# A change to a kernel

A Trainium2 kernel in raw Bass. Each change is traced through the code before it is run; then its result is given, and at the end why.

## The inputs

From the reference program:

~~~python
D_MODEL = 2048
BATCH = 1
SEQ = 256
DEPTH = 1
CHUNK = 64
N_MEM = 256
POOL_WINDOWS = (2, 4, 8, 16)
POOL_GROUPS = len(POOL_WINDOWS)
POOL_WIDTH = D_MODEL
POOL_GROUP_DIM = POOL_WIDTH // POOL_GROUPS
SSD_EXPAND = 2
SSD_INNER = SSD_EXPAND * D_MODEL
SSD_HEAD_DIM = 64
SSD_HEADS = SSD_INNER // SSD_HEAD_DIM
SSD_GROUPS = 8
SSD_STATE = 128
SSD_CONV = 4
SSD_CONV_DIM = SSD_INNER + 2 * SSD_GROUPS * SSD_STATE
N_BRANCH = 2
IN_COLS = POOL_WIDTH + SSD_INNER + SSD_CONV_DIM + SSD_HEADS + N_BRANCH * D_MODEL
X_HEADS = 4
X_HEAD_DIM = 128
X_WIDTH = X_HEADS * X_HEAD_DIM
D_FF = 5632
EPS = 1e-6
kernel_name = "hybrid_pool_ssd_macaron_sandwich_block"
~~~

The reference program's inputs, by name, type and shape:

~~~text
x: float32 [1, 256, 2048]
mem: float32 [1, 256, 2048]
ffn1_pre_g: float32 [1, 2048]
ffn1_w1: float32 [1, 2048, 5632]
ffn1_w3: float32 [1, 2048, 5632]
ffn1_w2: float32 [1, 5632, 2048]
ffn1_post_g: float32 [1, 2048]
mix_pre_g: float32 [1, 2048]
w_in: float32 [1, 2048, 16448]
b_gate: float32 [1, 4096]
pool_w: float32 [1, 4, 512, 512]
pool_scale: float32 [1, 2048]
w_pool_out: float32 [1, 2048, 2048]
conv_w: float32 [1, 4, 6144]
conv_b: float32 [1, 6144]
dt_bias: float32 [1, 64]
a_log: float32 [1, 64]
d_skip: float32 [1, 64]
ssd_norm_g: float32 [1, 4096]
w_ssd_out: float32 [1, 4096, 2048]
w_mix_out: float32 [1, 2048, 2048]
mix_post_g: float32 [1, 2048]
xattn_pre_g: float32 [1, 2048]
mem_norm_g: float32 [1, 2048]
w_q: float32 [1, 2048, 512]
w_k: float32 [1, 2048, 512]
w_v: float32 [1, 2048, 512]
w_xo: float32 [1, 512, 2048]
xattn_post_g: float32 [1, 2048]
ffn2_pre_g: float32 [1, 2048]
ffn2_w1: float32 [1, 2048, 5632]
ffn2_w3: float32 [1, 2048, 5632]
ffn2_w2: float32 [1, 5632, 2048]
ffn2_post_g: float32 [1, 2048]
~~~

## The kernel

This version passes the check below. Parts that the changes do not touch are left out, as marked.

~~~python
from contextlib import ExitStack
import concourse.bass as bass
from concourse import mybir
ALU = mybir.AluOpType
ACT = mybir.ActivationFunctionType
F32 = mybir.dt.float32
F32R = mybir.dt.float32r
BF16 = mybir.dt.bfloat16
AX = mybir.AxisListType
P = 128
RING = 4
AHEAD = 3
CK = 2
# ... lines 14 to 21 left out
def hybrid_block(nc, x, mem, ffn1_pre_g, ffn1_w1, ffn1_w3, ffn1_w2, ffn1_post_g, mix_pre_g, w_in, b_gate,
# ... lines 23 to 26 left out
    _, S, D = x.shape
    DFF = ffn1_w1.shape[2]
    INNER = w_ssd_out.shape[1]
    CONV = conv_w.shape[2]
    HEADS = dt_bias.shape[1]
    GROUPS = (CONV - INNER) // 2 // P
    HPG = HEADS // GROUPS
    T = S // P
    KD = D // P
    M = NCOL // P
    NJ = D // NCOL
    NP = DFF // NCOL
    CD = KD // CK
    CF = DFF // P // CK
    CI = INNER // P // CK
    CX = NCOL // P // CK
# ... lines 43 to 87 left out
    def slot(name):
        return jobs[name][0] % 2
# ... lines 90 to 112 left out
    def use(k, name):
        return areas[k].index(name) + 1
    split_kinds = ("pre0", "pre1", "pre2", "pre3", "hidden", "merged", "mem")
    splits = {k: [n for n in areas[k] if isinstance(n, tuple) and n[0] in split_kinds] for k in (0, 1)}
    def high_use(k, name):
        return sum(1 if n[0] in ("hidden", "merged") else 2 for n in splits[k][:splits[k].index(name) + 1])
    def pre_use(k, name):
        return [n for n in splits[k] if n[0][:3] == "pre"].index(name) + 1
    with ExitStack() as ctx:
# ... lines 122 to 124 left out
        wh = at("wh", 16, [P, RING, CK, NCOL], F32R)
        wl = at("wl", 32, [P, RING, CK, NCOL], F32R)
        res = at("res", 48, [P, T, D])
        uh = at("uh", 64, [P, KD, S], F32R)
        ul = at("ul", 80, [P, KD, S], F32R)
        hidh = at("hidh", 96, [P, DFF // P, S], F32R)
        hidl = at("hidl", 140, [P, DFF // P, S], F32R)
# ... lines 132 to 156 left out
        E = at("E", 140, [P, HPG, 2 * P])
# ... lines 158 to 192 left out
        V = at("V", 148, [P, T, NCOL])
# ... lines 194 to 196 left out
        oh = at("oh", 172, [P, M, S], F32R)
        ol = at("ol", 176, [P, M, S], F32R)
        smax = at("smax", 180, [P, 4, T * X_HEADS])
        row_bc = at("row_bc", 200, [P, 2, NCOL])
        d_bc = at("d_bc", 204, [P, HEADS])
        ident = at("ident", 204.5, [P, P])
        tri = at("tri", 205, [P, P])
        cols = at("cols", 205.5, [P, 368])
        stat = at("stat", 206.9375, [P, 32])
        ssq_job = stat[:, 0:8].rearrange("p (t j) -> p t j", t=T)
# ... lines 207 to 213 stand in the diff
            return [(0, q) for q in range(a)] + [(1, 0), (1, 1)] + late + [(1, 2), (1, 3)]
        def updated(n, t, q):
            return updates_before(n) + halves_order(n).index((t, q)) + 1
        def updates_before(n):
            return sum(UPDATES[b] for b in UPDATES if b < n)
        def squares_before(n):
            return n * T
        G_COL = {"pre0": 0, "pre1": KD, "pre2": 2 * KD, "pre3": 3 * KD, "mem": 4 * KD}
        PS_COL, NG_COL, CW_COL, CB_COL = 5 * KD, 6 * KD, 8 * KD, 8 * KD + 192
        J = ctx.enter_context(nc.psum_tensor("J", [P, 2, T, NCOL], F32))
        A = ctx.enter_context(nc.psum_tensor("A", [P, 2, T, NCOL], F32))
        def tok(s):
            return J[:, s]
# ... lines 227 to 231 left out
        def sem(name):
            return ctx.enter_context(nc.semaphore(name))
        loaded = [sem(f"loaded{i}") for i in range(RING)]
        high = sem("high")
        low = sem("low")
        panels = sem("panels")
        used = sem("used")
        evacuated = [sem("evacuated0"), sem("evacuated1")]
        row_loaded = [sem("row_loaded0"), sem("row_loaded1")]
        t_ready = [sem("t_ready0"), sem("t_ready1")]
        t_high = [sem("t_high0"), sem("t_high1")]
        t_moved = [sem("t_moved0"), sem("t_moved1")]
# ... lines 244 to 249 stand in the diff
        rows_loaded = sem("rows_loaded")
        ident_loaded = sem("ident_loaded")
        consts_loaded = sem("consts_loaded")
        cols_ready = sem("cols_ready")
        job_squares = sem("job_squares")
        res_ready = sem("res_ready")
# ... lines 256 to 329 left out
        def act_moves(name):
            return 128 * (SHARED_MOVES.index(name) + 1)
# ... lines 332 to 337 left out
            return x.rearrange("p k (a n) -> p k a n", n=32)
        def by_block(x, t):
            return x.rearrange("p k (a t n) -> p k t a n", t=T, n=32)[:, :, t]
        def hraw_blocks(t):
            return by_block(hraw[:], t)
        def squares_of(name):
# ... lines 344 to 349 stand in the diff
        def panel(w, k, col):
            return w[k * CK * P:(k + 1) * CK * P, col].rearrange("(k p) n -> p k n", p=P)
        C1 = D + INNER
        C3 = C1 + CONV + HEADS
        W_IN = w_in[0]
        block = ctx.enter_context(nc.Block())
        @block.sync
        def _(sp):
            chunk = [0]
            def load(src, i=None, per=0, view=None, top=False):
                c = chunk[0]
                r = c % RING
                if i is not None or c >= RING:
                    sp.wait_ge(low, lin(c - RING + 1, i, per))
# ... lines 364 to 372 left out
            def load_x(k):
                xs = x[0].rearrange("(t p) d -> p t d", p=P)
                if k == 0:
                    c = slice(0, NCOL // 2)
                    sp.dma_start(res[:, :, c], xs[:, :, c]).then_inc(x_first, 16)
                elif k in (1, 2, 4, 5):
                    q = {1: 0, 2: 1, 4: 2, 5: 3}[k]
                    c = slice(q * NCOL + (NCOL // 2 if q == 0 else 0), (q + 1) * NCOL)
                    sp.dma_start(res[:, :, c], xs[:, :, c]).then_inc(x_loaded[q], 16)
# ... lines 382 to 439 left out
            for n in range(UPDATES[4]):
                t = 0 if n < 2 else 1
                c = slice(n * D // 2, (n + 1) * D // 2) if n < 2 else slice((n - 2) * NCOL, (n - 1) * NCOL)
                sp.wait_ge(res_ready, updates_before(4) + n + 1)
                sp.dma_start(out[0, t * P:(t + 1) * P, c], res[:, t, c]).then_inc(stored, 16)
            sp.wait_ge(stored, 16 * UPDATES[4])
        @block.gpsimd
        def _(pool):
# ... lines 448 to 485 left out
            pool.wait_ge(used, end(("down", 0, NJ - 1)))
# ... lines 487 to 494 left out
            pool.wait_ge(t_moved[1], use(1, "csT"))
# ... lines 496 to 511 left out
            for g in range(GROUPS):
# ... lines 513 to 515 left out
                if g < GROUPS - 1:
                    pool.wait_ge(seg_ready, g + 1)
                    pool.wait_ge(conv_done, CONVS.index(("x", 0)) + g + 1)
# ... lines 519 to 529 left out
            pool.wait_ge(used, end(("ssd_out", NJ - 1)))
# ... lines 531 to 545 left out
        def _(pe):
            chunk = [0]
            def take(i=None, per=0):
                c = chunk[0]
                pe.wait_ge(high, lin(c + 1, i, per))
                pe.wait_ge(low, lin(c + 1, i, per))
# ... lines 552 to 557 left out
            def token_chunks(name, xh, xl, ks, last_k, i=None, per=0, before=None):
                o = tok(slot(name))
                for k in ks:
                    if before is not None:
                        before(k)
                    r = take(i, per)
                    for kk in range(CK):
                        for t in range(T):
                            a, b = xh[:, k * CK + kk, t * P:(t + 1) * P], xl[:, k * CK + kk, t * P:(t + 1) * P]
                            nc.tensor.matmul(o[:, t], b, wh[:, r, kk], start=(k == 0 and kk == 0), stop=False)
                            nc.tensor.matmul(o[:, t], a, wh[:, r, kk], start=False, stop=False)
# ... lines 569 to 575 stand in the diff
                    for k, r in held:
                        for kk in range(CK):
                            a, b = xh[:, k * CK + kk, t * P:(t + 1) * P], xl[:, k * CK + kk, t * P:(t + 1) * P]
                            nc.tensor.matmul(o[:, t], b, wh[:, r, kk], start=(k == 0 and kk == 0), stop=False)
                            nc.tensor.matmul(o[:, t], a, wh[:, r, kk], start=False, stop=False)
# ... lines 581 to 586 stand in the diff
                o = feat(slot(name))
                for k in ks:
                    if before is not None:
                        before(k)
                    r = take(i, per)
                    for kk in range(CK):
                        a, b = xh[:, k * CK + kk], xl[:, k * CK + kk]
                        for m in range(M):
                            h, l = wh[:, r, kk, m * P:(m + 1) * P], wl[:, r, kk, m * P:(m + 1) * P]
                            nc.tensor.matmul(o[:, m], h, b, start=(k == 0 and kk == 0 and m % 2 == 0), stop=False,
                                             skip_group_check=True)
                            nc.tensor.matmul(o[:, m], h, a, start=False, stop=False, skip_group_check=True)
                            mm = nc.tensor.matmul(o[:, m], l, a, start=False,
                                                  stop=(k == last_k and kk == CK - 1), skip_group_check=True)
                    mm.then_inc(used, 1)
            def claim_area(k, name, i=None, per=1):
                n = use(k, name) - 1
                if n >= 1:
                    pe.wait_ge(t_moved[k], lin(n, i, per))
            def fill(o, src, n):
                for _ in range(n):
                    nc.tensor.matmul(o, src[:], src[:], start=True, stop=True)
            def pass_chunk(name, n, k, order, feature=False, after_first=lambda: None):
                c = chunk[0]
                r = c % RING
                chunk[0] += 1
                q = k // 2
                a, area_name = q % 2, (f"pre{n}", q)
                pe.wait_ge(high, c + 1)
                pe.wait_ge(t_high[a], high_use(a, area_name) - 1 + k % 2)
                for p, which in enumerate(order):
                    if which == "low_x" and k % 2 == 0:
                        pe.wait_ge(half_low[a], pre_use(a, area_name))
                    elif which == "low_x":
                        pe.wait_ge(t_moved[a], use(a, area_name))
                    elif which == "low_w":
                        pe.wait_ge(low, c + 1)
                    xs = ul if which == "low_x" else uh
                    ws = wl if which == "low_w" else wh
                    for kk in range(CK):
                        begin = k == 0 and kk == 0 and p == 0
                        if feature:
                            for m in range(M):
                                mm = nc.tensor.matmul(feat(slot(name))[:, m], ws[:, r, kk, m * P:(m + 1) * P], xs[:, k * CK + kk],
                                                      start=(begin and m % 2 == 0), stop=False, skip_group_check=True)
                        else:
                            for t in range(T):
                                mm = nc.tensor.matmul(tok(slot(name))[:, t], xs[:, k * CK + kk, t * P:(t + 1) * P], ws[:, r, kk],
                                                      start=begin, stop=False)
                    if p == 0:
                        after_first()
                mm.then_inc(used, 1)
            W_FIRST = ("high", "low_w", "low_x")
            X_FIRST = ("high", "low_x", "low_w")
            def turn(k, src):
                o = area(k)
                for m in range(M):
                    for t in range(T):
                        tr = nc.tensor.transpose(o[:, m, t * P:(t + 1) * P], src[:, t, m * P:(m + 1) * P], ident[:])
                tr.then_inc(t_ready[k], 1)
            def turn_res(n, qs):
                for q in qs:
                    if n == 0:
                        pe.wait_ge(x_loaded[q], 16)
                    else:
                        pe.wait_ge(res_ready, updates_before(n) + T * (q + 1))
                    claim_area(q % 2, (f"pre{n}", q))
                    turn(q % 2, res[:, :, q * NCOL:(q + 1) * NCOL])
            def turn_half(n, t, q):
                pe.wait_ge(res_ready, updated(n, t, q))
                if t == 0:
                    claim_area(q % 2, (f"pre{n}", q))
                for m in range(M):
                    c = slice(q * NCOL + m * P, q * NCOL + (m + 1) * P)
# ... lines 661 to 666 stand in the diff
                    for t in range(T):
# ... lines 668 to 681 stand in the diff
                pass_chunk(name, n, 2, X_FIRST, feature)
                pass_chunk(name, n, 3, X_FIRST, feature)
            def pre_wait(n):
                def before(k):
                    if k % 2 == 0:
                        q = k // 2
                        pe.wait_ge(t_moved[q % 2], use(q % 2, (f"pre{n}", q)))
                return before
            def turn_rows():
                pe.wait_ge(rows_loaded, 16 * 9)
                widths = (P, 96, 96, 48)
                for n, wd in enumerate(widths):
                    tr = nc.tensor.transpose(J[:, 1, 0, sum(widths[:n]):sum(widths[:n + 1])], rows[0:wd, n, :], ident[0:wd, 0:wd])
                tr.then_inc(cols_ready, 1)
            def ffn(f):
# ... lines 697 to 700 left out
                def pair(i=None):
# ... lines 702 to 704 left out
                    before = pre_wait(n) if i is None else None
# ... lines 706 to 722 left out
                pair()
                with pe.Fori(1, NP) as j:
                    pair(j)
                pe.wait_ge(hid_low, turned_before(f + 1))
                chunk[0] = first(("down", f, 0))
                for j in range(NJ):
                    name = ("down", f, j)
                    claim(name)
                    token_chunks(name, hidh, hidl, range(2), CF - 1)
                    if j == 0:
                        turn_hidden()
                    token_chunks(name, hidh, hidl, range(2, CF - 3), CF - 1)
                    pe.wait_ge(t_moved[0], use(0, ("hidden", f, NP - 1)))
# ... lines 736 to 742 stand in the diff
            pe.wait_ge(ident_loaded, 16)
            pe.wait_ge(first_row_loaded, 16)
            nc.tensor.transpose(J[:, 0, 0, 0:KD], rows[0:KD, 0, :], ident[0:KD, 0:KD]).then_inc(cols_ready, 1)
            fill(J[:, 1, 1, 0:P], ident, 2)
            turn_x_half(0)
            fill(J[:, 1, 1, 0:P], ident, 5)
            turn_x_half(1)
            fill(J[:, 1, 1, 0:P], ident, 1)
# ... lines 751 to 754 left out
            token_chunks("pin0", uh, ul, range(4, 7), CD - 1, before=pre_wait(1))
            pe.wait_ge(normed, 2)
            claim_area(0, "rbc")
            nc.tensor.matmul(A[:, 0, 0, 0:S], ones[:], diag[:].rearrange("p t n -> p (t n)"), start=True, stop=True).then_inc(t_ready[0], 1)
            token_chunks("pin0", uh, ul, range(7, CD), CD - 1, before=pre_wait(1))
# ... lines 760 to 764 left out
            for k in range(KD):
                nc.tensor.matmul(o, wdh[:, k], ul[:, k], start=(k == 0), stop=False)
                nc.tensor.matmul(o, wdh[:, k], uh[:, k], start=False, stop=False)
                mm = nc.tensor.matmul(o, wdl[:, k], uh[:, k], start=False, stop=(k == KD - 1))
            mm.then_inc(used, 1)
# ... lines 770 to 779 left out
            for t in range(T):
                tr = nc.tensor.transpose(A[:, 1, 0, t * HEADS:(t + 1) * HEADS], dt_rows[:, t * P:(t + 1) * P], ident[0:HEADS, 0:HEADS])
            tr.then_inc(t_ready[1], 1)
# ... lines 783 to 788 left out
            nc.tensor.matmul(A[:, 1, 1, 0:HEADS], upper[:], small[:, AV], start=True, stop=True).then_inc(t_ready[1], 1)
            token_chunks("pin1", uh, ul, range(7, CD), CD - 1)
            claim_area(1, "csT")
            nc.tensor.transpose(A[:, 1, 0, 0:P], small[:, CS:CS + T].rearrange("p t h -> p (t h)"), ident[:]).then_inc(t_ready[1], 1)
# ... lines 793 to 806 left out
            def cb(half, pair):
                pe.wait_ge(bc_silu, 2 * half + 2)
                claim_area(1, ("cb", 2 * half + pair))
                for q in range(2):
                    m = 2 * pair + q
                    nc.tensor.matmul(A[:, 1, q, 0:S], bT[:, m, 0:P], cT[:, m, :], start=True, stop=True)
                    mm = nc.tensor.matmul(A[:, 1, q, S:S + P], bT[:, m, P:S], cT[:, m, P:S], start=True, stop=True)
                mm.then_inc(t_ready[1], 1)
# ... lines 815 to 821 left out
            def ssd(i=None):
                pe.wait_ge(w_ready, lin(GROUPS, i, 1) if i is None else i)
                pe.wait_ge(xdt_ready, lin(GROUPS, i, 1) if i is None else i)
                pe.wait_ge(t_moved[0], use(0, ("mid", GROUPS - 1)) - 1 if i is None else lin(use(0, ("mid", 0)) - 3, i, 2))
                nc.tensor.matmul(A[:, 0, 0], mid[:], Xrem[:], start=True, stop=True).then_inc(t_ready[0], 1)
                pe.wait_ge(t_moved[1], use(1, ("Y", GROUPS - 1)) - 1 if i is None else lin(use(1, ("Y", 0)) - 2, i, 1))
                for h in range(HPG):
                    c = slice(h * HEAD_DIM, (h + 1) * HEAD_DIM)
                    nc.tensor.matmul(A[:, 1, 0, c], E[:, h, 0:P], Xdt[:, 0, c], start=True, stop=True)
                    mm = nc.tensor.matmul(A[:, 1, 1, c], E[:, h, P:2 * P], Xdt[:, 1, c], start=True, stop=True)
                mm.then_inc(t_ready[1], 1)
            def turn_x(i=None):
                pe.wait_ge(xc_silu, GROUPS if i is None else i)
                n = use(0, ("xT", 0)) - 1
                pe.wait_ge(t_moved[0], n + 2 * (GROUPS - 1) if i is None else lin(n - 2, i, 2))
                for t in range(T):
                    for m in range(M):
                        tr = nc.tensor.transpose(A[:, 0, t, m * P:(m + 1) * P], xc[:, m, t * P:(t + 1) * P], ident[:])
                tr.then_inc(t_ready[0], 1)
# ... lines 841 to 880 left out
            for j in range(NJ):
# ... lines 882 to 884 left out
                for k in range(CD):
                    if j == 0 and k == 3:
                        turn_merged(NJ - 1)
                    if j == 0 and k == CD - 2:
                        pe.wait_ge(t_moved[0], use(0, ("merged", NJ - 1)))
# ... lines 890 to 896 left out
            feature_chunks("q", uh, ul, range(0, 2), CD - 1, before=pre_wait(2))
            turn_res(2, (2, 3))
            feature_chunks("q", uh, ul, range(2, CD), CD - 1, before=pre_wait(2))
# ... lines 900 to 903 left out
            for t in range(T):
                claim_area(t, f"score{t}")
                for h in range(X_HEADS):
                    mm = nc.tensor.matmul(area(t)[:, h], qT[:, h, t * P:(t + 1) * P], kT[:, h], start=True, stop=True)
                mm.then_inc(t_ready[t], 1)
            token_chunks("v", memh, meml, range(1, 7), CD - 1)
            pe.wait_ge(probs_scaled, T)
            for mt in range(T):
                claim_area(mt, f"probT{mt}")
                for h in range(X_HEADS):
                    for t in range(T):
                        tr = nc.tensor.transpose(area(mt)[:, h, t * P:(t + 1) * P], prob[:, t, h, mt * P:(mt + 1) * P], ident[:])
                tr.then_inc(t_ready[mt], 1)
            last_by_half("v", memh, meml, CD)
            claim("attend")
            for mt in range(T):
                pe.wait_ge(t_moved[mt], use(mt, f"probT{mt}"))
            for mt in range(T):
                pe.wait_ge(v_moved, mt + 1)
                for h in range(X_HEADS):
                    mm = nc.tensor.matmul(feat(slot("attend"))[:, h], V[:, mt, h * P:(h + 1) * P], probT[:, mt, h],
                                          start=(mt == 0 and h % 2 == 0), stop=(mt == T - 1), skip_group_check=True)
                    if mt == T - 1 and h % 2 == 1:
                        mm.then_inc(attended, 1)
            pe.wait_ge(o_low, 1)
# ... lines 929 to 935 stand in the diff
                    pe.wait_ge(evacuated[slot("attend")], moved("attend"))
                token_chunks(("xo", j), oh, ol, range(1, CX), CX - 1)
            ffn(1)
            assert chunk[0] == NCH
        @block.scalar
        def _(act):
            at_chunk = [0]
            act.dma_start(ident[:], identity).then_inc(ident_loaded, 16)
            act.dma_start(rows[0:KD, 0, :], ffn1_pre_g[0].rearrange("(b p) -> b p", p=P)).then_inc(first_row_loaded, 16)
            def advance(i=None, per=0):
                c = at_chunk[0] + AHEAD
                at_chunk[0] += 1
                if c < NCH:
                    r = c % RING
                    act.wait_ge(loaded[r], lin(16 * (c // RING + 1), i, 16 * per // RING))
                    if i is not None or c >= RING:
                        act.wait_ge(used, lin(c - RING + 1, i, per))
                    nc.scalar.activation(wh[:, r], raw[:, r], ACT.Copy).then_inc(high, 1)
# ... lines 954 to 957 left out
            def done(i=None, per=0):
                act.wait_ge(used, lin(at_chunk[0], i, per))
            def first_split(r):
                act.wait_ge(loaded[r], 16)
                nc.scalar.activation(wh[:, r], raw[:, r], ACT.Copy).then_inc(high, 1)
            roots = [0]
            def root(n, i=None, ap=slice(0, T)):
                act.wait_ge(var_ready, lin(n, i, 1))
                nc.scalar.activation(ss[:, ap], sv[:, ap], ACT.Sqrt).then_inc(root_ready, 1)
            def fetch_root(n):
                nc.scalar.activation(stat[:, 28 + n:29 + n], ident[:, 0:1], ACT.Sqrt)
            def next_root(ap=slice(0, T)):
                roots[0] += 1
                root(roots[0], None, ap)
            def job_square(name, n, col):
                if n >= 1:
                    act.wait_ge(job_squares, n)
                for t in range(T):
# ... lines 976 to 982 stand in the diff
                to(end(name) - 2)
                act.wait_ge(evacuated[slot(before)], moved(before))
                for t in range(T):
# ... lines 986 to 993 stand in the diff
                    act.wait_ge(var_ready, roots[0])
# ... lines 995 to 1000 stand in the diff
                area_high(k, gain, dst, range(M))
            def area_high(k, gain, dst, ms):
                for m in ms:
                    a = nc.scalar.activation(dst[:, m], area(k)[:, m], ACT.Copy, scale=cols[:, gain + m:gain + m + 1])
                    if m % 2 == 1:
                        a.then_inc(t_high[k], 1)
            def pre_high(n, q):
                split_area(q % 2, (f"pre{n}", q), G_COL[f"pre{n}"] + q * M, uh[:, q * M:(q + 1) * M])
            def res_square(n, t):
# ... lines 1010 to 1013 left out
                else:
                    act.wait_ge(res_ready, updates_before(n + 1))
                nc.scalar.activation(F[:, t], res[:, t], ACT.Square, accum_out=ssq_res[:, t:t + 1]).then_inc(res_squares, 1)
            def pre_norm_behind(n, first_splits=lambda r: None):
                if n == 0:
                    act.wait_ge(x_half_turned, 1)
                    area_high(0, G_COL["pre0"], uh, range(0, 2))
                    first_splits(0)
                    act.wait_ge(t_ready[0], 1)
                    area_high(0, G_COL["pre0"], uh, range(2, M))
                    first_splits(1)
# ... lines 1025 to 1031 stand in the diff
                pre_high(n, 2)
                advance()
                if n == 0:
                    advance()
                pre_high(n, 3)
                advance()
# ... lines 1038 to 1042 left out
            def ffn(f):
# ... lines 1044 to 1057 left out
                def last_high():
                    act.wait_ge(t_ready[0], use(0, ("hidden", f, NP - 1)))
                    nc.scalar.activation(hidh[:, (NP - 1) * M:NP * M], area(0), ACT.Copy).then_inc(t_high[0], 1)
                c0 = first(("gate", f, 0))
                def pair(i=None):
# ... lines 1063 to 1070 left out
                pair()
                with act.Fori(1, NP) as j:
                    pair(j)
                d0 = first(("down", f, 0))
# ... lines 1075 to 1077 left out
                fetch_root(1 + f)
                for j in range(NJ - 1):
                    to(end(("down", f, j)))
                    done()
                    if j >= 1:
                        job_square(("down", f, j), squares_of(("down", f, j)), slice(j, j + 1))
# ... lines 1084 to 1090 stand in the diff
            pre_norm_behind(0, first_split)
            ffn(0)
            pre_norm_behind(1)
            def tokens_out(name, dst, i=None, per=0):
                n = f_number(name)
                act.wait_ge(used, lin(end(name), i, per))
                if n >= 1 or i is not None:
                    act.wait_ge(f_turned, lin(n, i, 1))
                for t in range(T):
                    a = nc.scalar.activation(dst[:, t], tok(slot(name))[:, t], ACT.Copy, scale=sr_u[:, t:t + 1])
# ... lines 1101 to 1115 left out
            act.wait_ge(t_moved[1], use(1, "dt"))
            nc.scalar.activation(dtw[:, EX:EX + T], dtw[:, DTR:DTR + T], ACT.Abs).then_inc(dt_func, 1)
            act.wait_ge(dt_func, 2)
            nc.scalar.activation(dtw[:, EX:EX + T], dtw[:, EX:EX + T], ACT.Exp, scale=-1.0).then_inc(dt_func, 1)
# ... lines 1120 to 1122 left out
            def pool_high(g):
                act.wait_ge(pooled_ready, g + 1)
                if g >= 1:
                    act.wait_ge(used, end(f"pw{g - 1}"))
                nc.scalar.activation(poolh[:], win_a[:], ACT.Copy).then_inc(pooled_high, 1)
# ... lines 1128 to 1187 left out
            def finish_z(g0, i=None):
                act.wait_ge(used, lin(end(("z", g0)), i, 2 * CD))
# ... lines 1190 to 1196 left out
            def x_copy(g0, i=None):
                act.wait_ge(t_ready[0], lin(use(0, ("xT", g0)), i, 2))
                nc.scalar.activation(X[:], A[:, 0], ACT.Copy).then_inc(t_moved[0], 1)
# ... lines 1200 to 1262 left out
            for j in range(NJ):
# ... lines 1264 to 1270 left out
                else:
                    to(nxt + 3)
                    act.wait_ge(t_ready[0], use(0, ("merged", j)))
                    nc.scalar.activation(uh[:, j * M:(j + 1) * M], area(0), ACT.Copy).then_inc(t_high[0], 1)
            to(first(("mix_out", 0)) + 4)
            act.wait_ge(mem_loaded, 16)
            for t in range(T):
                if t >= 1:
                    act.wait_ge(mem_squares, t)
                nc.scalar.activation(mem_junk[:], memx[:, t], ACT.Square, accum_out=ssq_res[:, t:t + 1]).then_inc(mem_squares, 1)
# ... lines 1281 to 1299 left out
            nc.scalar.activation(k_raw[:], tok(slot("k")), ACT.Copy).then_inc(evacuated[slot("k")], 1)
# ... lines 1301 to 1309 left out
            nc.scalar.activation(qT[:], feat(slot("q")), ACT.Copy).then_inc(evacuated[slot("q")], 1)
# ... lines 1311 to 1320 left out
            for mt in range(T):
                act.wait_ge(t_ready[mt], use(mt, f"probT{mt}"))
                nc.scalar.activation(probT[:, mt], area(mt), ACT.Copy).then_inc(t_moved[mt], 1)
            to(end("v"))
            act.wait_ge(half_done, half("v"))
            nc.scalar.activation(V[:, 0], tok(slot("v"))[:, 0], ACT.Copy).then_inc(v_moved, 1)
            done()
            nc.scalar.activation(V[:, 1], tok(slot("v"))[:, 1], ACT.Copy).then_inc(v_moved, 1)
            act.wait_ge(v_moved, T)
            act.sem_inc(evacuated[slot("v")], 1)
            for b in range(2):
                act.wait_ge(attended, b + 1)
                nc.scalar.activation(oh[:, 2 * b:2 * b + 2], feat(slot("attend"))[:, 2 * b:2 * b + 2], ACT.Copy).then_inc(o_high, 1)
            for j in range(NJ):
                if j == 0:
# ... lines 1336 to 1342 stand in the diff
                job_square(("xo", j), squares_of(("xo", j)), col=slice(j, j + 1))
            pre_norm_behind(3)
            ffn(1)
        @block.vector
        def _(dve):
            at_chunk = [0]
# ... lines 1349 to 1354 left out
            def advance(i=None, per=0):
                c = at_chunk[0] + AHEAD
                at_chunk[0] += 1
                if c < NCH:
                    r = c % RING
                    dve.wait_ge(high, lin(c + 1, i, per))
                    nc.vector.tensor_tensor(wl[:, r], raw[:, r], wh[:, r].bitcast(F32), ALU.subtract).then_inc(low, 1)
# ... lines 1362 to 1365 left out
            def done(i=None, per=0):
                dve.wait_ge(used, lin(at_chunk[0], i, per))
            def first_split(r):
                dve.wait_ge(high, r + 1)
                nc.vector.tensor_tensor(wl[:, r], raw[:, r], wh[:, r].bitcast(F32), ALU.subtract).then_inc(low, 1)
            roots = [0]
            def inv_root(total, n_elem, ap=slice(0, T)):
                roots[0] += 1
                nc.vector.tensor_scalar(sv[:, ap], total, 1.0 / n_elem, EPS, ALU.mult, ALU.add).then_inc(var_ready, 1)
# ... lines 1375 to 1383 left out
            def gain_product(name, i, col):
                row_wait(name, i)
                nc.vector.tensor_tensor(F[:, :, col], tok(slot(name)),
                                        row_bc[:, slot(name)].unsqueeze(1).to_broadcast([P, T, NCOL]),
                                        ALU.mult).then_inc(evacuated[slot(name)], 1)
            def post_var(factor):
                link(nc.vector.tensor_reduce(ssum, ssq_job, AX.X, ALU.add))
                f = factor ** -2
                nc.vector.tensor_scalar(sv, ssum, f / D, f * EPS, ALU.mult, ALU.add).then_inc(var_ready, 1)
            def update(n, t, c):
                nc.vector.scalar_tensor_tensor(out=res[:, t, c], in0=F[:, t, c], scalar=sr[:, t:t + 1], in1=res[:, t, c],
                                               op0=ALU.mult, op1=ALU.add).then_inc(res_ready, 1)
            def post_norm(n, last_name, pause=lambda: None):
# ... lines 1397 to 1401 left out
                for q in range(NJ):
                    for t in range(T):
                        update(n, t, slice(q * NCOL, (q + 1) * NCOL))
                    if q == 1:
                        pause()
            def partial(factor):
                f = factor ** -2
                link(nc.vector.tensor_reduce(ssum, ssq_job[:, :, 0:NJ - 1], AX.X, ALU.add))
# ... lines 1410 to 1415 stand in the diff
                col = slice((NJ - 1) * NCOL, D)
                def quarter(t, q):
                    update(n, t, slice(q * NCOL, (q + 1) * NCOL))
                def gain(t):
                    if t == 0:
                        row_wait(name)
                    g = nc.vector.tensor_tensor(F[:, t, col], tok(slot(name))[:, t], row_bc[:, slot(name)], ALU.mult)
# ... lines 1423 to 1431 left out
                for t in range(T):
                    dve.wait_ge(half_squares, T * HALF_NORMS.index(n) + t + 1)
                    if n not in T0_FIRST:
                        gain(t)
                        inverse(t)
                        if t == 0:
                            for q in range(2):
                                update(n, t, slice(q * D // 2, (q + 1) * D // 2))
                        else:
                            for q in range(NJ):
                                quarter(t, q)
                    elif t == 0:
                        inverse(t)
                        for q in range(NJ - 1):
                            quarter(0, q)
# ... lines 1447 to 1457 stand in the diff
                        quarter(1, 2)
                        gain(t)
                        lows(1)
                        advance()
                        quarter(1, 3)
                to(end(name))
            def low_area(k, name, gain, hi, dst, ms):
                for m in ms:
                    if m % 2 == 0:
                        dve.wait_ge(t_high[k], high_use(k, name) - 1 + m // 2)
                    l = nc.vector.scalar_tensor_tensor(out=dst[:, m], in0=area(k)[:, m], scalar=cols[:, gain + m:gain + m + 1],
                                                       in1=hi[:, m].bitcast(F32), op0=ALU.mult, op1=ALU.subtract)
                    if m == 1:
                        l.then_inc(half_low[k], 1)
                    elif m == M - 1:
                        l.then_inc(t_moved[k], 1)
            def pre_low(n, q, ms=range(M)):
                low_area(q % 2, (f"pre{n}", q), G_COL[f"pre{n}"] + q * M, uh[:, q * M:(q + 1) * M], ul[:, q * M:(q + 1) * M], ms)
            def pre_root(n):
                dve.wait_ge(res_squares, squares_before(n) + T)
                roots[0] += 1
                nc.vector.tensor_scalar(sv, ssq_res, 1.0 / D, EPS, ALU.mult, ALU.add).then_inc(var_ready, 1)
                dve.wait_ge(root_ready, roots[0])
            def pre_norm_behind(n, first_splits=lambda r: None):
# ... lines 1482 to 1494 left out
                if n == 0:
                    dve.wait_ge(cols_ready, 3)
                    nc.vector.tensor_copy(cols[:, KD:], J[:, 1, 0, KD:368]).then_inc(cols_ready, 1)
# ... lines 1498 to 1508 left out
            def turn_blocks(dst, src, done):
                for t in range(T):
                    tr = nc.vector.transpose(dst.rearrange("p c k t n -> p t k c n")[:, t], src[:, t].rearrange("p (k c n) -> p k c n", k=M, n=32))
                tr.then_inc(done, 1)
            def ffn(f):
# ... lines 1514 to 1524 left out
                def last_low():
                    dve.wait_ge(t_high[0], high_use(0, ("hidden", f, NP - 1)))
                    sl = slice((NP - 1) * M, NP * M)
                    nc.vector.tensor_tensor(hidl[:, sl], area(0), hidh[:, sl].bitcast(F32), ALU.subtract).then_inc(t_moved[0], 1)
                def pair(i=None):
# ... lines 1530 to 1556 left out
            nc.vector.tensor_copy(cols[:, 0:KD], J[:, 0, 0, 0:KD]).then_inc(cols_ready, 1)
# ... lines 1558 to 1562 left out
            def pool_window(g):
# ... lines 1564 to 1578 left out
                nc.vector.tensor_tensor(win_a[:], win_b[:], pool_x[:], ALU.subtract).then_inc(pooled_ready, 1)
            def pool_low(g):
                dve.wait_ge(pooled_high, g + 1)
                nc.vector.tensor_tensor(pooll[:], win_a[:], poolh[:].bitcast(F32), ALU.subtract).then_inc(pooled_low, 1)
# ... lines 1583 to 1620 left out
            dve.wait_ge(t_ready[0], use(0, "rbc"))
            nc.vector.tensor_copy(rbc[:], A[:, 0, 0, 0:S]).then_inc(t_moved[0], 1)
            to(end("pin0"))
            turn_tokens("pin0", f_raw)
            dve.wait_ge(t_moved[0], use(0, "rbc"))
# ... lines 1626 to 1628 left out
            nc.vector.tensor_tensor(dt_rows[:], J[0:HEADS, slot("dt"), 0, 0:S], rbc[0:HEADS], ALU.mult).then_inc(evacuated[slot("dt")], 1)
            to(end("dt") + 2)
            dve.wait_ge(mix_loaded, 64)
            dve.wait_ge(t_ready[1], use(1, "dt"))
            dtr, ab, ex, lg = (dtw[:, n:n + T] for n in (DTR, AB, EX, LG))
            dtv, av = (small[:, n:n + T] for n in (DTV, AV))
            nc.vector.tensor_tensor(dtr, A[:, 1, 0, 0:T * HEADS].rearrange("p (t h) -> p t h", t=T),
                                    dtb_bc[:].unsqueeze(1).to_broadcast([P, T, HEADS]), ALU.add).then_inc(t_moved[1], 1)
# ... lines 1637 to 1649 left out
            nc.vector.scalar_tensor_tensor(out=av, in0=dtv, scalar=-1.0, in1=small[:, EA].unsqueeze(1).to_broadcast([P, T, HEADS]),
                                           op0=ALU.mult, op1=ALU.mult).then_inc(a_ready, 1)
# ... lines 1652 to 1656 left out
            dve.wait_ge(t_ready[1], use(1, "cs"))
            link(nc.vector.tensor_copy(small[:, REM], A[:, 1, 1, 0:HEADS]))
            nc.vector.tensor_copy(small[:, CS:CS + T], A[:, 1, 0, 0:T * HEADS].rearrange("p (t h) -> p t h", t=T)).then_inc(t_moved[1], 1)
            for g in range(3):
                to(end(f"pin{g + 1}"))
                turn_tokens(f"pin{g + 1}", f_raw)
                if g == 0:
                    dve.wait_ge(t_ready[1], use(1, "csT"))
                    nc.vector.tensor_copy(cst[:], A[:, 1, 0, 0:P]).then_inc(t_moved[1], 1)
# ... lines 1666 to 1674 left out
            with dve.Fori(0, NJ) as j:
# ... lines 1676 to 1690 left out
                nc.vector.tensor_tensor(F[:, :, bass.ds(j * NCOL, NCOL)], tok(slot(("pool_out", 0))), sig_a[:],
                                        ALU.mult).then_inc(merged, 1)
# ... lines 1693 to 1703 left out
            def cb_masked(half, pair):
                dve.wait_ge(t_ready[1], use(1, ("cb", 2 * half + pair)))
# ... lines 1706 to 1710 left out
                l.then_inc(t_moved[1], 1)
# ... lines 1712 to 1715 left out
            dve.wait_ge(t_moved[1], use(1, ("cb", 1)))
# ... lines 1717 to 1723 left out
            def finish_gate(g0, i=None):
                dve.wait_ge(t_ready[1], lin(use(1, ("Y", g0)), i, 1))
# ... lines 1726 to 1764 left out
            def group(i=None):
# ... lines 1766 to 1770 left out
                def subtract(hs):
# ... lines 1772 to 1984 left out
~~~

## The check

Each version is built for the chip and then run in the instruction-level simulator with its race detector on. The run must end, and the outputs must be finite and agree with the reference within bounds. A version can fail by a data race, a semaphore race, a deadlock, NaN or inf, wrong values, a read of memory that it has not written, or a refusal by the build. The simulator fills memory that was never written with NaN and refuses most reads of bytes that still belong to an earlier tile.

## Change 1, to the kernel above

~~~diff
--- before.py
+++ after.py
@@ -207,7 +207,7 @@
         ssum, sv, ss, sr, ssq_res, sr_u, sr_q, part = (stat[:, 8 + 2 * i:10 + 2 * i] for i in range(8))
         HALF_NORMS = (1, 3, 4)
         UPDATES = {1: NJ * T, 2: NJ * T, 3: NJ * T, 4: 2 + NJ}
-        T0_FIRST = {1: NJ, 3: NJ - 1}
+        T0_FIRST = {1: NJ - 1, 3: NJ - 1}
         def halves_order(n):
             a = T0_FIRST[n]
             late = [(0, q) for q in range(a, NJ)]
@@ -244,6 +244,9 @@
         x_loaded = [sem(f"x_loaded{q}") for q in range(4)]
         x_first = sem("x_first")
         x_half_turned = sem("x_half_turned")
+        lead_turned = sem("lead_turned")
+        lead_high = sem("lead_high")
+        lead_low = sem("lead_low")
         fill_ready = sem("fill_ready")
         half_low = [sem("half_low0"), sem("half_low1")]
         first_row_loaded = sem("first_row_loaded")
@@ -344,6 +347,9 @@
             stage = ("down", 0) if name[:2] == ("down", 0) else ("down", 1) if name[:2] == ("down", 1) else name[0]
             before = {("down", 0): 0, "mix_out": NJ - 1, "xo": 2 * NJ - 1, ("down", 1): 3 * NJ - 2}[stage]
             return before + name[-1]
+        LEADS = (1, 3)
+        def lead_pair(n, pair):
+            return 2 * LEADS.index(n) + pair + 1
         HALVES = {("down", 0, NJ - 1): 3, "v": 1, ("xo", NJ - 1): CX, ("down", 1, NJ - 1): 3}
         def half(name):
             return list(HALVES).index(name) + 1
@@ -569,7 +575,7 @@
                             mm = nc.tensor.matmul(o[:, t], a, wl[:, r, kk], start=False,
                                                   stop=(k == last_k and kk == CK - 1))
                     mm.then_inc(used, 1)
-            def last_by_half(name, xh, xl, n):
+            def last_by_half(name, xh, xl, n, lead=None):
                 o = tok(slot(name))
                 held = [(k, take()) for k in range(n - HALVES[name], n)]
                 for t in range(T):
@@ -581,6 +587,8 @@
                             mm = nc.tensor.matmul(o[:, t], a, wl[:, r, kk], start=False, stop=(k == n - 1 and kk == CK - 1))
                         if t == T - 1:
                             mm.then_inc(used, 1)
+                        if t == T - 1 and lead is not None and k == n - HALVES[name] + 1:
+                            turn_lead(lead, 0)
                     if t == 0:
                         mm.then_inc(half_done, 1)
             def feature_chunks(name, xh, xl, ks, last_k, i=None, per=0, before=None):
@@ -661,6 +669,35 @@
                     tr = nc.tensor.transpose(area(q % 2)[:, m, t * P:(t + 1) * P], res[:, t, c], ident[:])
                 if t == T - 1:
                     tr.then_inc(t_ready[q % 2], 1)
+            def turn_lead(n, t):
+                pe.wait_ge(res_ready, updated(n, t, 0))
+                if t == 0:
+                    claim_area(0, (f"pre{n}", 0))
+                for m in range(M):
+                    tr = nc.tensor.transpose(A[:, 0, t, m * P:(m + 1) * P], res[:, t, m * P:(m + 1) * P], ident[:])
+                tr.then_inc(lead_turned if t == 0 else t_ready[0], 1)
+            def half_pass(name, n, k, t, which, begin=False):
+                c = chunk[0] + k
+                r = c % RING
+                area_name = (f"pre{n}", 0)
+                if which == "low_w":
+                    pe.wait_ge(low, c + 1)
+                else:
+                    pe.wait_ge(high, c + 1)
+                if t == 0:
+                    pe.wait_ge(lead_low if which == "low_x" else lead_high, lead_pair(n, k))
+                elif which != "low_x":
+                    pe.wait_ge(t_high[0], high_use(0, area_name) - 1 + k)
+                elif k == 0:
+                    pe.wait_ge(half_low[0], pre_use(0, area_name))
+                else:
+                    pe.wait_ge(t_moved[0], use(0, area_name))
+                xs = ul if which == "low_x" else uh
+                ws = wl if which == "low_w" else wh
+                for kk in range(CK):
+                    mm = nc.tensor.matmul(tok(slot(name))[:, t], xs[:, k * CK + kk, t * P:(t + 1) * P], ws[:, r, kk],
+                                          start=begin and kk == 0, stop=False)
+                return mm
             def turn_x_half(h):
                 pe.wait_ge(x_loaded[0] if h else x_first, 16)
                 for m in range(2 * h, 2 * h + 2):
@@ -668,14 +705,22 @@
                         tr = nc.tensor.transpose(area(0)[:, m, t * P:(t + 1) * P], res[:, t, m * P:(m + 1) * P], ident[:])
                 tr.then_inc(t_ready[0] if h else x_half_turned, 1)
             def after_halves(name, n, feature=False):
-                idle = J[:, slot(name), 1, 0:P]
-                turn_half(n, 0, 0)
                 turn_half(n, 0, 1)
-                fill(idle, ident, 8)
-                turn_half(n, 1, 0)
-                fill(idle, ident, 5)
-                pass_chunk(name, n, 0, W_FIRST, feature, after_first=lambda: turn_half(n, 1, 1))
-                pass_chunk(name, n, 1, X_FIRST, feature)
+                half_pass(name, n, 0, 0, "high", begin=True)
+                half_pass(name, n, 0, 0, "low_w")
+                turn_lead(n, 1)
+                half_pass(name, n, 0, 0, "low_x")
+                half_pass(name, n, 1, 0, "high")
+                half_pass(name, n, 0, 1, "high", begin=True)
+                half_pass(name, n, 0, 1, "low_w")
+                turn_half(n, 1, 1)
+                half_pass(name, n, 1, 0, "low_x")
+                half_pass(name, n, 0, 1, "low_x").then_inc(used, 1)
+                half_pass(name, n, 1, 1, "high")
+                half_pass(name, n, 1, 1, "low_x")
+                half_pass(name, n, 1, 0, "low_w")
+                half_pass(name, n, 1, 1, "low_w").then_inc(used, 1)
+                chunk[0] += 2
                 for q in (2, 3):
                     for t in range(T):
                         turn_half(n, t, q)
@@ -736,7 +781,7 @@
                     if j < NJ - 1:
                         token_chunks(name, hidh, hidl, range(CF - 3, CF), CF - 1)
                     else:
-                        last_by_half(name, hidh, hidl, CF)
+                        last_by_half(name, hidh, hidl, CF, lead=1 if f == 0 else None)
                 chunk[0] = end(("down", f, NJ - 1))
             pe.wait_ge(fill_ready, 1)
             fill(J[:, 1, 1, 0:P], ones, 9)
@@ -929,7 +974,7 @@
             for j in range(NJ):
                 claim(("xo", j))
                 if j == NJ - 1:
-                    last_by_half(("xo", j), oh, ol, CX)
+                    last_by_half(("xo", j), oh, ol, CX, lead=3)
                     break
                 token_chunks(("xo", j), oh, ol, range(0, 1), CX - 1)
                 if j == 0:
@@ -976,7 +1021,13 @@
                     sq = nc.scalar.activation(A[:, 1, t], tok(slot(name))[:, t], ACT.Square, accum_out=ssq_job[:, t, col])
                 sq.then_inc(job_squares, 1)
             halved = [0]
-            def last_squares(name, factor):
+            def lead_high_copy(n, t, ms):
+                for m in ms:
+                    c = G_COL[f"pre{n}"] + m
+                    a = nc.scalar.activation(uh[:, m, t * P:(t + 1) * P], A[:, 0, t, m * P:(m + 1) * P], ACT.Copy, scale=cols[:, c:c + 1])
+                    if m % 2 == 1:
+                        a.then_inc(lead_high if t == 0 else t_high[0], 1)
+            def last_squares(name, factor, lead=None):
                 j = NJ - 1
                 f = factor ** -2
                 before = names[number(name) - 1]
@@ -986,8 +1037,11 @@
                     if t == 0:
                         act.wait_ge(half_done, half(name))
                     else:
+                        if lead == 1:
+                            act.wait_ge(lead_turned, LEADS.index(lead) + 1)
+                            lead_high_copy(lead, 0, range(0, 2))
                         act.wait_ge(used, end(name))
-                    nc.scalar.activation(tok(slot(before))[:, 0], tok(slot(name))[:, t], ACT.Square,
+                    nc.scalar.activation(tok(slot(before))[:, 1], tok(slot(name))[:, t], ACT.Square,
                                          accum_out=ssq_job[:, t, j:j + 1]).then_inc(half_squares, 1)
                     halved[0] += 1
                     roots[0] += 1
@@ -995,6 +1049,11 @@
                     act.wait_ge(half_squares, halved[0])
                     nc.scalar.activation(ss[:, t:t + 1], ssq_job[:, t, j:j + 1], ACT.Sqrt, bias=part[:, t:t + 1],
                                          scale=f / D).then_inc(root_ready, 1)
+                if lead is not None:
+                    act.wait_ge(lead_turned, LEADS.index(lead) + 1)
+                    if lead == 1:
+                        act.wait_ge(lead_low, lead_pair(lead, 0))
+                    lead_high_copy(lead, 0, range(2 if lead == 1 else 0, M))
                 to(end(name) - 1)
             def split_area(k, name, gain, dst):
                 act.wait_ge(t_ready[k], use(k, name))
@@ -1025,7 +1084,8 @@
                     pre_high(n, 1)
                     first_splits(2)
                 else:
-                    pre_high(n, 0)
+                    act.wait_ge(t_ready[0], use(0, (f"pre{n}", 0)))
+                    lead_high_copy(n, 1, range(M))
                     advance()
                     pre_high(n, 1)
                 advance()
@@ -1084,7 +1144,7 @@
                     else:
                         act.wait_ge(evacuated[slot(("up", f, 0))], moved(("up", f, NP - 1)))
                         job_square(("down", f, j), squares_of(("down", f, j)), slice(j, j + 1))
-                last_squares(("down", f, NJ - 1), 0.5)
+                last_squares(("down", f, NJ - 1), 0.5, lead=1 if f == 0 else None)
             act.wait_ge(ident_loaded, 16)
             fetch_root(0)
             act.wait_ge(cols_ready, 2)
@@ -1336,7 +1396,7 @@
                     to(end(("xo", 0)) - 1)
                     fetch_root(3)
                 if j == NJ - 1:
-                    last_squares(("xo", j), 1.0)
+                    last_squares(("xo", j), 1.0, lead=3)
                     break
                 to(end(("xo", j)))
                 done()
@@ -1410,6 +1470,22 @@
                 for t in range(T):
                     ap = slice(t, t + 1)
                     nc.vector.tensor_scalar(part[:, ap], ssum[:, ap], f / D, f * EPS, ALU.mult, ALU.add).then_inc(var_ready, 1)
+            def lead_low_copy(n, t, ms):
+                for m in ms:
+                    if t == 0 and m % 2 == 0:
+                        dve.wait_ge(lead_high, lead_pair(n, m // 2 if n == 1 else 1))
+                    elif t == T - 1 and m == 0:
+                        dve.wait_ge(t_high[0], high_use(0, (f"pre{n}", 0)))
+                    c = G_COL[f"pre{n}"] + m
+                    ts = slice(t * P, (t + 1) * P)
+                    l = nc.vector.scalar_tensor_tensor(out=ul[:, m, ts], in0=A[:, 0, t, m * P:(m + 1) * P], scalar=cols[:, c:c + 1],
+                                                       in1=uh[:, m, ts].bitcast(F32), op0=ALU.mult, op1=ALU.subtract)
+                    if t == 0 and m % 2 == 1:
+                        l.then_inc(lead_low, 1)
+                    elif m == 1:
+                        l.then_inc(half_low[0], 1)
+                    elif m == M - 1:
+                        l.then_inc(t_moved[0], 1)
             def post_halves(n, name, factor, lows=lambda q: None):
                 partial(factor)
                 to(end(name) - 2)
@@ -1447,11 +1523,15 @@
                         gain(t)
                         for q in range(NJ - 1, T0_FIRST[n]):
                             quarter(0, q)
+                        if n == 1:
+                            dve.wait_ge(lead_turned, LEADS.index(n) + 1)
+                            lead_low_copy(n, 0, range(0, 2))
                     else:
                         inverse(t)
                         quarter(1, 0)
                         quarter(1, 1)
-                        lows(0)
+                        lead_low_copy(n, 0, range(2 if n == 1 else 0, M))
+                        lead_low_copy(n, 1, range(M))
                         advance()
                         for q in range(T0_FIRST[n], NJ):
                             quarter(0, q)
~~~

### Trace

1. Hunks in order.
- T0_FIRST[1] goes from 4 to 3, which reorders `halves_order(1)`.
- Three semaphores are added: lead_turned, lead_high, lead_low.
- `LEADS` and `lead_pair` are added: values 1, 2 for n=1 and 3, 4 for n=3.
- `last_by_half` gains `lead` and calls `turn_lead(lead, 0)` inside its t=1 half.
- `turn_lead` (bank A[:,0,t]) and `half_pass` (bank J[slot,t]) are new.
- `after_halves` loses its fills, turn_half of q=0 and pass_chunk 0 and 1; it gains twelve half passes.
- ("down",0,3) passes lead=1 and ("xo",3) passes lead=3.
- ScalarE: `lead_high_copy`; the square's junk moves from J[before,0] to J[before,1]; `pre_high(n,0)` is replaced.
- VectorE: `lead_low_copy` replaces `lows(0)`, with an early pair for n=1.

2. Sizes: NCOL=512, so T=2, M=NJ=4, CF=22, CX=2. Each J[:,s,t] or A[:,k,t] is 512 fp32, one 2 KiB bank. The old q=0 layout `area(0)[:, m, t*P...]` mixes both t in a bank; the new one puts t in bank t. Do all users of ("pre1",0) and ("pre3",0) agree? The writer is `A[:, 0, t, m*P...]`, and both copies read the same expression. The uh/ul destination `[:, m, t*P:(t+1)*P]` is what `half_pass` reads at `k*CK+kk`. They agree.

3. Update order for n=1: with a=3 it is (0,0),(0,1),(0,2),(1,0),(1,1),(0,3),(1,2),(1,3). VectorE at t=0 runs quarters 0 to 2; `range(NJ-1, T0_FIRST[n])` is empty. At t=1 it runs (1,0),(1,1), then `range(3,4)` gives (0,3), then (1,2),(1,3). `updated(1,1,0)` is 4 past the base and matches. gain(0) precedes (0,3). The left-out lines of `res_square` may use these counts; n=3 already has this order.

4. Can `turn_lead(1,0)` hang inside last_by_half? Held chunks are 19, 20, 21, all taken beforehand. At t=1 after k=20, TensorE waits for res_ready of (0,0). That needs VectorE's t=0 after half_squares and the root; ScalarE supplies both after `half_done`, incremented at the end of t=0. No need for chunk 21 appears. The claim waits only for the previous area-0 use, the hidden transpose, whose low copy precedes the down tail. For xo, k=1 is the last chunk, and `mm.then_inc(used, 1)` comes before the turn, so ScalarE's `used >= end(name)` can be met.

5. n=1 handshake: lead_turned=1. ScalarE copies m=0,1 and lead_high becomes 1. VectorE waits `lead_pair(1,0)`=1, subtracts, and lead_low becomes 1. ScalarE squares t=1, then waits lead_low>=1, copies m=2,3, and lead_high becomes 2. VectorE at m=2 waits 2, and lead_low becomes 2. The bank A[:,0,0] is thus never read by both engines at once, which the Trainium skill's PSUM page forbids even for two reads. The wait on lead_low is the line that keeps it so.

6. n=3 handshake: lead_turned=2; ScalarE copies all four m's and lead_high goes 3, 4. VectorE waits `lead_pair(3,1)`=4 for both pairs, so again no shared read. lead_low goes 3, 4. TensorE's waits are 3 and 4. Counts close.

7. t=1: `turn_lead(n,1)` increments t_ready[0] once; ScalarE waits for the use number and copies four, incrementing t_high[0] twice, as `high_use` counts for a pre split. VectorE waits for the full high_use before reading A[:,0,1]. half_low[0] rises at m=1 and t_moved[0] at m=3, once each. VectorE's t=0 lows may overlap ScalarE's t=1 highs, in different banks.

8. TensorE's walk in after_halves. `high` pass 0/t=0 needs high>=end+1; ScalarE's earlier `to(end(name)-2)` splits through chunk end. `low_w` needs low>=end+1; VectorE's `to(end(name)-2)` gives it. Then turn_lead(n,1) needs (1,0). Next low_x needs lead_low of pair 0. k=1 high needs high>=end+2 from ScalarE's `to(end(name)-1)`; its ring wait is used>=end-2, met by chunk end-3's t=1 half (down) or by the preceding job (xo).

9. Does VectorE block something TensorE needs before turn_lead(n,1)? VectorE's wait on t_high[0] comes after (1,0) and (1,1), after both lead_low pairs and after chunk end's split. So turn_lead(n,1), turn_half(n,1,1) and k=1/t=0 low_x do not depend on what follows that wait. The last two low_w passes need low>=end+2, from the `advance()` after the lows. No cycle.

10. Sums: bank t=0 receives k0 high, low_w, low_x and k1 high, low_x, low_w; bank t=1 the same. `start` is set only on the first matmul of k0 high in each bank, and `first_mm` clears only that bank. The first `used` follows all six k0 passes, the second all k1 passes. MATMULs complete in program order by the TensorE page, so freeing the ring slots is sound. `chunk[0] += 2` agrees with c=chunk+k.

11. `half_pass` always writes tok layout, ignoring `feature`. Would gate or pin0 be feature layout? pin0 continues with `token_chunks("pin0", ...)`; for the gate the call is left out, but hidden is transposed into place after gating, which fits token layout.

12. Junk squares: the next job uses the slot of `before`. TensorE's t=0 passes write J[before,0] while ScalarE's t=1 square may still write J[before,1]: different banks. The old choice [:,0] would now collide. TensorE's first write to bank 1 waits t_high[0], incremented after ScalarE has waited `half_squares >= halved[0]`, so the square is finished. The fills into that bank are gone.

13. Early writes of uh/ul: during down's last half TensorE reads hidh/hidl at 96 to 184 KiB, not 64 to 96; old gate/up readers ended long before. For xo the turn follows all its matmuls. Operands: one PSUM and one SBUF input on VectorE, fp32 and f32r as in `low_area`. Each new semaphore has one incrementing engine.

14. Later quarters: the claim for ("pre",2) waits t_moved[0] from the m=3 low; ("pre",3) waits t_moved[1] from lows(1), which VectorE reaches after (1,2). (1,3) comes after lows(1) and before TensorE's final turn needs it. Progress holds.

15. Weighing: no fault appears on the printed lines. The riskiest access is the shared reading of bank A[:,0,0] by ScalarE and VectorE, closed by `act.wait_ge(lead_low, lead_pair(lead, 0))` for n=1 and by the wait for pair 1 for n=3. What remains uncertain are the left-out callers of after_halves and `res_square`. The forecast is a pass.

Verdict before the run: it passes the check (chance of passing: 83 in 100).

### Result

The version passed the check. It also gave the right result on a Trainium2 chip.

## Why change 1 passed

A near version failed with a data race:

~~~text
PsumBankConflict: PSUM bank conflict (core 0): Activation READ(A) and the earlier DVE READ(A) both use PSUM bank 4, partitions 0-31, and nothing orders them: the earlier instruction is DVE instruction #362 and engine Activation is only synchronized with DVE instructions through #357.
[cut]
~~~

From that version to this one:

~~~diff
--- before.py
+++ after.py
@@ -1052,4 +1052,6 @@
                 if lead is not None:
                     act.wait_ge(lead_turned, LEADS.index(lead) + 1)
+                    if lead == 1:
+                        act.wait_ge(lead_low, lead_pair(lead, 0))
                     lead_high_copy(lead, 0, range(2 if lead == 1 else 0, M))
                 to(end(name) - 1)
@@ -1472,5 +1474,5 @@
                 for m in ms:
                     if t == 0 and m % 2 == 0:
-                        dve.wait_ge(lead_high, lead_pair(n, m // 2))
+                        dve.wait_ge(lead_high, lead_pair(n, m // 2 if n == 1 else 1))
                     elif t == T - 1 and m == 0:
                         dve.wait_ge(t_high[0], high_use(0, (f"pre{n}", 0)))
~~~

The place most likely to break is bank `A[:, 0, 0]`, where ScalarE makes `uh` and VectorE makes `ul` from the same transposed half. The Trainium skill's PSUM page supplies the rule: two engines must not use one bank and quadrant at once, reads against reads included.

For n=1 the bank passes by turns. ScalarE copies m=0,1 and `lead_high` reaches 1; VectorE subtracts them and `lead_low` reaches 1. `act.wait_ge(lead_low, lead_pair(lead, 0))` then holds ScalarE's m=2,3, and VectorE resumes at `lead_high` 2. For n=3 ScalarE copies all four first, and `m // 2 if n == 1 else 1` makes VectorE wait for `lead_pair(3, 1)` = 4.

The near version lacked both. Its message reports an Activation READ and an earlier DVE READ in PSUM bank 4 with nothing ordering them. J fills four banks and A the next four, so bank 4 fits `A[:, 0, 0]` if J and A are allocated in that order from bank 0. The message does not name the pair; likely it is ScalarE's m=2,3 against VectorE's m=0,1 at n=1, which is met first. The n=3 overlap is visible in the differing line, but no message shows it separately.

The trace in hindsight. The forecast was right. Steps 5 and 6 decided it: 1, 1, 2, 2 for n=1 and 3, 4 for n=3 recount correctly, and the near run shows that the order is needed.

Step 12 is too wide in "The old choice [:,0] would now collide". That can happen only for n=1, where `lead_high` reaches 1 before the t=1 square. For n=3 both `lead_high` increments follow the squares, so TensorE's first pass is ordered after them.

Step 3 left `res_square` open, and step 11 inferred the token layout because the callers of `after_halves` are left out. The passing run settles both for the simulator, and the correct chip result agrees.

To carry over. When a change lets two engines work through one PSUM bank in pieces, check that each piece's read waits for the other engine's last access to that bank, even where both only read and the columns differ.
